# A change to a kernel

A Trainium2 kernel in Tile. Each change is traced through the code before it is run; then its result is given, and at the end why.

## The inputs

From the reference program:

~~~python
D_MODEL = 1024
BATCH = 1
SEQ = 2048
DEPTH = 1
CHUNK = 64
Q_BLOCK = 128
SB_HEADS = 16
SB_HEAD_DIM = 64
SB_WIDTH = SB_HEADS * SB_HEAD_DIM
CV_WIDTH = D_MODEL
CV_KERNEL = 31
LN_EPS = 1e-5
DEEPNORM_ALPHA = (2.0 * DEPTH) ** 0.25
DEEPNORM_BETA = (8.0 * DEPTH) ** -0.25
SPLIT_SIZES = (SB_WIDTH, SB_WIDTH, SB_WIDTH, SB_WIDTH, CV_WIDTH, CV_WIDTH, CV_WIDTH, D_MODEL, D_MODEL)
IN_WIDTH = sum(SPLIT_SIZES)
SPLIT_POINTS = tuple(int(i) for i in np.cumsum(SPLIT_SIZES)[:-1])
kernel_name = "stickbreak_conformer_gated_hybrid"
_first_inputs = setup_inputs
_narrow_inputs = setup_inputs
_drawn_inputs = setup_inputs
def setup_inputs(seed: int = 0) -> dict:
    key = jax.random.key(seed)
    ks = jax.random.split(key, 14)
    n = lambda kk, shape: jax.random.normal(kk, shape, dtype=jnp.float32)
    x = n(ks[0], (BATCH, SEQ, D_MODEL))
    ln_in_g = 1.0 + 0.02 * n(ks[1], (D_MODEL,))
    ln_in_b = 0.02 * n(ks[2], (D_MODEL,))
    w_in = n(ks[3], (DEPTH, D_MODEL, IN_WIDTH)) * D_MODEL ** -0.5
    w_sb_proj = n(ks[4], (DEPTH, SB_WIDTH, D_MODEL)) * (SB_WIDTH ** -0.5) * DEEPNORM_BETA
    conv_w = n(ks[5], (DEPTH, CV_KERNEL, CV_WIDTH)) * CV_KERNEL ** -0.5
    conv_b = 0.02 * n(ks[6], (DEPTH, CV_WIDTH))
    conv_ln_g = 1.0 + 0.02 * n(ks[7], (DEPTH, CV_WIDTH))
    conv_ln_b = 0.02 * n(ks[8], (DEPTH, CV_WIDTH))
    w_cv_proj = n(ks[9], (DEPTH, CV_WIDTH, D_MODEL)) * (CV_WIDTH ** -0.5) * DEEPNORM_BETA
    w_out = n(ks[10], (DEPTH, D_MODEL, D_MODEL)) * (D_MODEL ** -0.5) * DEEPNORM_BETA
    ln_post_g = 1.0 + 0.02 * n(ks[11], (DEPTH, D_MODEL))
    ln_post_b = 0.02 * n(ks[12], (DEPTH, D_MODEL))
    return {"x": x, "ln_in_g": ln_in_g, "ln_in_b": ln_in_b, "w_in": w_in,
            "w_sb_proj": w_sb_proj, "conv_w": conv_w, "conv_b": conv_b,
            "conv_ln_g": conv_ln_g, "conv_ln_b": conv_ln_b, "w_cv_proj": w_cv_proj,
            "w_out": w_out, "ln_post_g": ln_post_g, "ln_post_b": ln_post_b}
def setup_inputs(seed=0):
    import zlib
    import numpy as np
    out = dict(_first_inputs(seed))
    spreads = {}
    factors = {'ln_in_b': 2.759,
     'conv_b': 8.0,
     'conv_ln_g': 8.0,
     'conv_ln_b': 8.0,
     'ln_post_g': 2.829,
     'ln_post_b': 2.887}
    for name, (base, spread) in spreads.items():
        noise = np.random.default_rng([zlib.crc32(name.encode()), seed]).standard_normal(out[name].shape)
        drawn = base * np.exp(spread * noise) if base else spread * noise
        out[name] = __import__('jax').numpy.asarray(drawn.astype(out[name].dtype))
    for name, factor in factors.items():
        out[name] = (out[name] * factor).astype(out[name].dtype)
    return out
def setup_inputs(seed=0):
    out = dict(_narrow_inputs(seed))
    wider = {'conv_ln_g': 6.74, 'conv_ln_b': 7.01, 'ln_post_g': 3.18, 'ln_post_b': 3.18}
    for name, times in wider.items():
        mean = out[name].mean()
        out[name] = (mean + times * (out[name] - mean)).astype(out[name].dtype)
    return out
def setup_inputs(seed=0):
    import zlib
    import numpy as np
    out = dict(_drawn_inputs(seed))
    spreads = {}
    factors = {}
    for name, (base, spread) in spreads.items():
        noise = np.random.default_rng([zlib.crc32(name.encode()), seed]).standard_normal(out[name].shape)
        drawn = base * np.exp(spread * noise) if base else spread * noise
        out[name] = __import__('jax').numpy.asarray(drawn.astype(out[name].dtype))
    for name, factor in factors.items():
        out[name] = (out[name] * factor).astype(out[name].dtype)
    return out
~~~

## The kernel

This version passes the check below.

~~~python
from contextlib import ExitStack
import concourse.bass as bass
import concourse.tile as tile
from concourse import mybir
from concourse.masks import make_identity
from concourse._compat import with_exitstack
F32 = mybir.dt.float32
F32R = mybir.dt.float32r
AF = mybir.ActivationFunctionType
ALU = mybir.AluOpType
P = 128
S = 2048
D = 1024
KB = D // P
CH = 512
NCH = S // CH
HALF = 1024
NPAIR = 8
KW = 31
EPS = 1e-5
ALPHA = 2.0 ** 0.25
QS = 0.125
LOW = 10_000_000
NBW = 4
LEAD = 5.0
LAG = 3
I0 = 1
PACE = 0.8
NQ = 4
R0 = 17
R1 = 3
QW = 256
COL_Q, COL_K, COL_V, COL_Z, COL_CV, COL_CG, COL_ZC, COL_GS, COL_GC = [i * D for i in range(9)]
@with_exitstack
def layer_kernel(ctx: ExitStack, tc, x, w_in, w_sb, w_cv, w_out, vecs, cw, rows, out):
    nc = tc.nc
    PS = bass.MemoryType.PSUM
    ctx.enter_context(tc.manual_schedule(engines={mybir.EngineType.PE}))
    const = ctx.enter_context(tc.tile_pool(name="const", bufs=1))
    ident = const.tile([P, P], F32, name="ident")
    make_identity(nc, ident)
    ones = const.tile([P, P], F32, name="ones")
    nc.gpsimd.memset(ones, 1.0 / D)
    vec = const.tile([P, 5, KB], F32, name="vec")
    nc.sync.dma_start(out=vec, in_=vecs)
    g_in, b_in, c_b, c_g, c_lb = (vec[:, i, :] for i in range(5))
    cwt = const.tile([P, KB, KW], F32, name="cwt")
    nc.sync.dma_start(out=cwt, in_=cw)
    csum = const.tile([P, KB, (KW + 1) // 2], F32, name="csum")
    nc.vector.tensor_copy(out=csum, in_=cwt[:, :, KW - 1::-2])
    nc.vector.tensor_tensor(out=csum[:, :, :KW // 2], in0=csum[:, :, :KW // 2], in1=cwt[:, :, KW - 2::-2], op=ALU.add)
    mhalf = const.tile([P, 1], F32, name="mhalf")
    nc.gpsimd.memset(mhalf, -0.5)
    mrs = const.tile([P, S // P, 2], F32, name="mrs")
    def dram(shape, dt, name):
        return tc.dram_tile(shape, dt, name=name)
    def dma(dst, src):
        nc.sync.dma_start(out=dst.bitcast(F32) if dst.dtype == F32R else dst,
                          in_=src.bitcast(F32) if src.dtype == F32R else src)
    CM = [(c, m) for c in range(NCH) for m in range(KB)]
    asb = {(c, m): dram([P, CH], F32, f"asb{c}_{m}") for c, m in CM}
    acv = {(c, m): dram([P, CH], F32, f"acv{c}_{m}") for c, m in CM}
    mdr = {(c, m): dram([P, CH], F32, f"mdr{c}_{m}") for c, m in CM}
    pdr = {(c, m): dram([P, CH], F32, f"pdr{c}_{m}") for c, m in CM}
    qdr = {(c, m): dram([2, P, CH], F32R, f"qdr{c}_{m}") for c, m in CM}
    kdr = {(c, m): dram([2, P, CH], F32R, f"kdr{c}_{m}") for c, m in CM}
    vdr = {(c, m, a): dram([P, 4, P], F32R, f"vdr{c}_{m}_{a}") for c, m in CM for a in (0, 1)}
    gat = {(c, m, e): dram([P, CH], F32, f"gat{c}_{m}{e}") for c, m in CM for e in ("s", "c", "z", "b", "u")}
    mud = {c: dram([P, CH], F32, f"mud{c}") for c in range(NCH)}
    xdr = {(c, e): dram([P, KB, CH], F32R, f"xdr{c}_{e}") for c in (2, 3) for e in (0, 1)}
    ydr = {(h, m): dram([P, 2, HALF // 2], F32, f"ydr{h}_{m}") for h in (0, 1) for m in range(KB)}
    ydq = {(h, m): dram([P, 2, HALF // 2], F32, f"ydq{h}_{m}") for h in (0, 1) for m in range(KB)}
    def split(src, hi, lo):
        nc.scalar.activation(hi, src, AF.Copy)
        nc.vector.tensor_tensor(out=lo, in0=src, in1=hi.bitcast(F32), op=ALU.subtract)
    def rsqrt_eps(dst, var, n):
        nc.gpsimd.tensor_scalar(out=dst, in0=var, scalar1=EPS, scalar2=None, op0=ALU.add)
        nc.gpsimd.tensor_tensor(out=dst, in0=dst, in1=mhalf.to_broadcast([P, n]), op=ALU.pow)
    xa = ctx.enter_context(tc.tile_pool(name="xa", bufs=2))
    wp = ctx.enter_context(tc.tile_pool(name="wp", bufs=2))
    sg_p = ctx.enter_context(tc.tile_pool(name="sg", bufs=2))
    cv_p = ctx.enter_context(tc.tile_pool(name="cv", bufs=1))
    sm = ctx.enter_context(tc.tile_pool(name="sm", bufs=4))
    mm_p = ctx.enter_context(tc.tile_pool(name="mmp", bufs=2, space=PS))
    tp_p = ctx.enter_context(tc.tile_pool(name="tpp", bufs=2, space=PS))
    def st(dt=F32):
        return sg_p.tile([P, CH], dt, name="st", tag="st", bufs=7)
    def tpt():
        return tp_p.tile([P, CH], F32, name="tp")
    def load_w(src, col):
        hi = wp.tile([P, KB, P], F32R, name="whi", bufs=2)
        lo = wp.tile([P, KB, P], F32R, name="wlo", bufs=2)
        for g in range(2):
            ks = slice(g * 4, g * 4 + 4)
            raw = wp.tile([P, 4, P], F32, name="wraw", bufs=2)
            nc.sync.dma_start(out=raw, in_=src[col // P][:, ks])
            split(raw, hi[:, ks], lo[:, ks])
        return hi, lo
    class Fill:
        def __init__(self):
            self.pieces = []
            self.blocks = []
            self.later = []
        def add(self, cost, fn):
            self.pieces.append((cost, fn))
            for e in self.later:
                e[0] -= 1
            due = [e[1] for e in self.later if e[0] <= 0]
            self.later = [e for e in self.later if e[0] > 0]
            self.pieces += due
        def delay(self, n, cost, fn):
            self.later.append([n, (cost, fn)])
        def weights(self, n):
            if n < len(self.blocks) and "w" not in self.blocks[n]:
                self.blocks[n]["w"] = load_w(*self.blocks[n]["src"])
        def parts(self, src, col, xs, use):
            b = {"src": (src, col)}
            me = len(self.blocks)
            self.blocks.append(b)
            def chunk(c, acts):
                box = {}
                def piece(g):
                    if g == 0:
                        self.weights(me)
                        box["ps"] = mm_p.tile([P, CH], F32, name="mm")
                    wh, wl = b["w"]
                    xh, xl = acts()
                    for kb in (2 * g, 2 * g + 1):
                        for n, (l, r) in enumerate(((wh, xh), (wh, xl), (wl, xh))):
                            nc.tensor.matmul(box["ps"], lhsT=l[:, kb], rhs=r[kb], start=(kb == 0 and n == 0),
                                             stop=(kb == KB - 1 and n == 2))
                    if g == 3:
                        with tc.high_priority(offset=500):
                            use(c, box["ps"])
                return [(1.3, lambda g=g: piece(g)) for g in range(4)]
            return [chunk(c, acts) for c, acts in xs], (0, lambda: self.weights(me + 1))
        def extend(self, pieces):
            for p_ in pieces:
                self.add(*p_)
        def soon(self, items, first=1, every=1):
            for k, p_ in enumerate(items):
                self.delay(first + every * k, *p_)
        def block(self, src, col, xs, use, after=None):
            chunks, nxt = self.parts(src, col, xs, use)
            for n, ((c, _), p_) in enumerate(zip(xs, chunks)):
                for g, piece in enumerate(p_):
                    self.add(*piece)
                    if n == 0 and g == 1:
                        self.add(*nxt)
                if after:
                    after(self, c)
        def pair(self, one, two, first=(), freed=((), ())):
            (a, na), (b, nb) = self.parts(*one), self.parts(*two)
            first = list(first)
            if first:
                self.extend(first[:4])
                for g in range(4):
                    self.extend([a[0][g], b[0][g]] + first[4 + 2 * g:6 + 2 * g])
                    if g == 0:
                        self.add(*na)
                for g in range(4):
                    self.extend([a[1][g]] + first[12 + 2 * g:14 + 2 * g])
            else:
                self.extend(a[0][:2] + [na] + a[0][2:])
                self.extend(b[0][:1])
                self.soon(freed[0])
                self.extend(b[0][1:])
                self.extend(a[1])
            self.extend(b[1][:1] + [nb])
            self.soon(freed[1])
            self.extend(b[1][1:])
    xt = {}
    def half(h):
        return (2 * h + 1, 2 * h)
    def xs(h):
        return [(c, lambda c=c: xt[c]) for c in half(h)]
    def prep(c):
        rows_ = []
        def load(j):
            rb = c * 4 + j
            bs = sm.tile([P, 2, 6], F32, name="bs")
            xr = [kv.tile([P, CH], F32, name="xr", tag="k2" if j < 2 else "v2", bufs=8) for _ in range(2)]
            for q in range(2):
                nc.sync.dma_start(out=xr[q], in_=x[rb * P:(rb + 1) * P, q * CH:(q + 1) * CH])
                nc.vector.bn_stats(out=bs[:, q], in_=xr[q])
            nc.vector.bn_aggr(out=mrs[:, rb], in_=bs)
            rsqrt_eps(mrs[:, rb, 1:2], mrs[:, rb, 1:2], 1)
            for q in range(2):
                nc.vector.tensor_scalar(out=xr[q], in0=xr[q], scalar1=mrs[:, rb, 0:1], scalar2=mrs[:, rb, 1:2],
                                        op0=ALU.subtract, op1=ALU.mult)
            rows_.append(xr)
        def turn(kb):
            xh, xl = xa_tile(xt, c)
            tp = tpt()
            for j in range(4):
                nc.tensor.transpose(out=tp[:, j * P:(j + 1) * P],
                                    in_=rows_[j][kb // 4][:, kb % 4 * P:(kb % 4 + 1) * P], identity=ident)
            f = st()
            nc.scalar.activation(f, tp, AF.Identity, scale=g_in[:, kb:kb + 1], bias=b_in[:, kb:kb + 1])
            split(f, xh, xl)
            if c >= 2:
                dma(xdr[c, 0][:, kb], xh)
                dma(xdr[c, 1][:, kb], xl)
        return [(0, lambda j=j: load(j)) for j in range(4)], [(0.44, lambda kb=kb: turn(kb)) for kb in range(KB)]
    def xa_tile(to, key):
        t = [xa.tile([P, CH], F32R, name=n, bufs=2 * KB) for n in ("xh", "xl")]
        hi, lo = to.setdefault(key, ([], []))
        hi.append(t[0])
        lo.append(t[1])
        return t
    def reprep(c):
        def load(kb):
            if kb == 0:
                xt.pop(c)
            for e, t in enumerate(xa_tile(xt, c)):
                dma(t, xdr[c, e][:, kb])
        return [(0, lambda kb=kb: load(kb)) for kb in range(KB)]
    def use_qk(dr, i):
        def use(c, ps):
            hi, lo = st(F32R), st(F32R)
            split(ps, hi, lo)
            dma(dr[c, i][0], hi)
            dma(dr[c, i][1], lo)
        return use
    def block_v(F, i, h):
        vs = {}
        def use(c, ps):
            vs[c] = st()
            nc.scalar.activation(vs[c], ps, AF.Copy)
        def turn(c):
            tp = tpt()
            for j in range(4):
                nc.tensor.transpose(out=tp[:, j * P:(j + 1) * P], in_=vs[c][:, j * P:(j + 1) * P], identity=ident)
            for a in range(2):
                t = st(F32R)
                tv = t.rearrange("p (b e d) -> p b e d", b=4, e=2)
                split(tp.rearrange("p (b e d) -> p b e d", b=4, e=2)[:, :, a], tv[:, :, a], tv[:, :, 1 - a])
                dma(vdr[c, i, a], tv.rearrange("p b e d -> p b (e d)"))
        F.block(w_in, COL_V + i * P, xs(h), use, after=lambda F, c: F.delay(3, 0.44, lambda: turn(c)))
    def silu_to(i, e):
        def use(c, ps):
            s = st()
            nc.scalar.activation(s, ps, AF.Sigmoid)
            nc.vector.tensor_tensor(out=s, in0=ps, in1=s, op=ALU.mult)
            dma(gat[c, i, e], s)
        return use
    def sig_to(i, e):
        def use(c, ps):
            s = st()
            nc.scalar.activation(s, ps, AF.Sigmoid)
            dma(gat[c, i, e], s)
        return use
    def even_odd(t):
        return t.rearrange("p (e n) -> p n e", e=2)
    def block_u(F, m, h):
        sg = {}
        def use_g(c, ps):
            sg[c] = sg_p.tile([P, CH], F32, name="gt", bufs=2)
            nc.scalar.activation(sg[c], ps, AF.Sigmoid)
        def use_v(c, ps):
            u = st()
            nc.vector.tensor_tensor(out=even_odd(u), in0=ps, in1=sg[c], op=ALU.mult)
            dma(gat[c, m, "u"], u)
            if c == 2 * h:
                slow.extend(conv(m, h))
        F.block(w_in, COL_CG + m * P, xs(h), use_g)
        F.block(w_in, COL_CV + m * P, xs(h), use_v)
    H0, H1 = (KW + 1) // 2, KW // 2
    ysum = {}
    HN = HALF // 2
    def conv(m, h):
        n = HN + H1
        def load():
            u = cv_p.tile([P, 2, HN + H0], F32, name="cu")
            for q in range(2):
                dma(u[:, :, q * 256:(q + 1) * 256], gat[2 * h + q, m, "u"].rearrange("p (e n) -> p e n", e=2))
            if h == 1:
                nc.gpsimd.memset(u[:, :, HN:HN + H1], 0.0)
            else:
                dma(u[:, :, HN:HN + H1], gat[2, m, "u"].rearrange("p (e n) -> p e n", e=2)[:, :, :H1])
            return u
        def run():
            u = load()
            for _ in range(4):
                yield
            d0 = cv_p.tile([P, n], F32, name="cd")
            y = cv_p.tile([P, 2, HN], F32, name="cy")
            u0, u1, y0, y1 = u[:, 0], u[:, 1], y[:, 0], y[:, 1]
            nc.vector.tensor_scalar(out=y1, in0=u1[:, :HN], scalar1=csum[:, m, 0:1], scalar2=c_b[:, m:m + 1],
                                    op0=ALU.mult, op1=ALU.add)
            yield
            def tap(dst, src, j, t, first):
                nc.vector.scalar_tensor_tensor(out=dst, in0=src[:, j:j + HN], scalar=t, in1=first, op0=ALU.mult, op1=ALU.add)
            for j in range(1, H0):
                tap(y1, u1, j, csum[:, m, j:j + 1], y1)
                yield
            nc.vector.tensor_tensor(out=d0, in0=u0[:, :n], in1=u1[:, :n], op=ALU.subtract)
            yield
            nc.vector.tensor_tensor(out=u1[:, :n - 1], in0=u0[:, 1:n], in1=u1[:, :n - 1], op=ALU.subtract)
            yield
            for j in range(H0):
                tap(y0, d0, j, cwt[:, m, KW - 1 - 2 * j:KW - 2 * j], y0 if j else y1)
                yield
            for j in range(H1):
                tap(y1, u1, j, cwt[:, m, KW - 2 - 2 * j:KW - 1 - 2 * j], y1)
                yield
            dma(ydr[h, m], y)
            if m == 0:
                ysum[h] = cv_p.tile([P, 2, HN], F32, name="ys")
                nc.vector.tensor_copy(out=ysum[h], in_=y)
            else:
                nc.vector.tensor_tensor(out=ysum[h], in0=ysum[h], in1=y, op=ALU.add)
        return [run()]
    def conv_mean(h):
        def mean(c):
            ps, mu = tpt(), st()
            nc.tensor.matmul(ps, lhsT=ones, rhs=ysum[h][:, :, c % 2 * 256:c % 2 * 256 + 256], start=True, stop=True)
            nc.scalar.activation(mu, ps, AF.Copy)
            dma(mud[c], mu)
        return [lambda c=c: mean(c) for c in half(h)]
    def conv_ln(c):
        nb = CH // P
        box = {}
        hs = slice(c % 2 * 256, c % 2 * 256 + 256)
        h = c // 2
        def copied(ps):
            dst = sg_p.tile([P, CH], F32, name="mu", bufs=1)
            nc.scalar.activation(dst, ps, AF.Copy)
            return dst
        def s2(m):
            y = st()
            dma(y.rearrange("p (e n) -> p e n", e=2), ydr[h, m][:, :, hs])
            nc.vector.tensor_tensor(out=y, in0=y, in1=box["mu"], op=ALU.subtract)
            dma(ydq[h, m][:, :, hs], y.rearrange("p (e n) -> p e n", e=2))
            nc.scalar.activation(y, y, AF.Square)
            if m == 0:
                box["sq"] = sg_p.tile([P, CH], F32, name="sum", bufs=1)
                nc.vector.tensor_copy(out=box["sq"], in_=y)
            else:
                nc.vector.tensor_tensor(out=box["sq"], in0=box["sq"], in1=y, op=ALU.add)
        def m1():
            box["mu"] = sg_p.tile([P, CH], F32, name="mu", bufs=1)
            dma(box["mu"], mud[c])
        def m2():
            ps = tpt()
            for b in range(nb):
                nc.tensor.matmul(ps[:, b:b + 1], lhsT=box["sq"][:, b * P:(b + 1) * P], rhs=ones[:, 0:1], start=True, stop=True)
            v = sm.tile([P, nb], F32, name="var", bufs=2)
            nc.vector.tensor_copy(out=v, in_=ps[:, :nb])
            rsqrt_eps(v, v, nb)
            box["v"] = v
        def m3():
            ps = tpt()
            rb = st()
            nc.vector.tensor_copy(out=rb.rearrange("p (b r) -> p b r", b=nb), in_=box["v"].unsqueeze(2).to_broadcast([P, nb, P]))
            for b in range(nb):
                nc.tensor.matmul(ps[:, b * P:(b + 1) * P], lhsT=rb[:, b * P:(b + 1) * P], rhs=ident, start=True, stop=True)
            box["rs"] = copied(ps)
        def s3(m):
            y, s, z = st(), st(), st()
            dma(y.rearrange("p (e n) -> p e n", e=2), ydq[h, m][:, :, hs])
            dma(z, gat[c, m, "z"])
            nc.vector.tensor_tensor(out=y, in0=y, in1=box["rs"], op=ALU.mult)
            nc.scalar.activation(s, y, AF.Sigmoid, scale=c_g[:, m:m + 1], bias=c_lb[:, m:m + 1])
            nc.scalar.activation(y, y, AF.Identity, scale=c_g[:, m:m + 1], bias=c_lb[:, m:m + 1])
            nc.vector.tensor_tensor(out=y, in0=y, in1=s, op=ALU.mult)
            nc.vector.tensor_tensor(out=z, in0=even_odd(y), in1=z, op=ALU.mult)
            dma(acv[c, m], z)
        wait = [lambda: None] * 3
        return ([m1] + wait + [(lambda m=m: s2(m)) for m in range(KB)] + wait + [m2] + wait + [m3]
                + [(lambda m=m: s3(m)) for m in range(KB)])
    def attention(at, kv, lg_p, pv_p):
        dd = at.tile([P, HALF + 1], F32, name="dd", bufs=1)
        nc.gpsimd.memset(dd, 0.0)
        nc.vector.tensor_copy(out=dd[:, 1:129], in_=ident)
        zero = at.tile([P, 1], F32, name="zero", bufs=1)
        nc.gpsimd.memset(zero, 0.0)
        def head(i, a, h):
            k2, v2, qd, ql = {}, {}, {}, {}
            chunks = half(h)
            def load():
                for c in chunks:
                    qs = slice(a * 64, a * 64 + 64)
                    qd[c] = kv.tile([P, CH], F32R, name="qd", bufs=4)
                    for e in range(2):
                        dma(qd[c][e * 64:e * 64 + 64], qdr[c, i][0][qs])
                    ql[c] = kv.tile([64, CH], F32R, name="ql", bufs=4)
                    dma(ql[c], qdr[c, i][1][qs])
                for c in ([1, 0, 2, 3] if h == 0 else [3, 2]):
                    k2[c] = kv.tile([P, CH], F32R, name="k2", bufs=8)
                    for e in range(2):
                        dma(k2[c][e * 64:e * 64 + 64], kdr[c, i][e][qs])
                    v2[c] = kv.tile([P, 4, P], F32R, name="v2", bufs=8)
                    dma(v2[c], vdr[c, i, a])
            po = {}
            steps = []
            for qc in (2 * chunks[0] + 1, 2 * chunks[0], 2 * chunks[1] + 1, 2 * chunks[1]):
                r0 = qc * QW
                pieces = [(r0, HALF), (HALF, S)] if h == 0 else [(r0, S)]
                prev = {}
                for pi, (lo, hi) in enumerate(pieces):
                    steps.append(make_step(i, a, qc, lo, hi, pi == 0, pi == len(pieces) - 1, k2, v2, qd, ql, po, prev,
                                           load if not steps else None))
            return steps
        def make_step(i, a, qc, lo, hi, diag, last, k2, v2, qd, ql, po, prev, load):
            c, q = qc // 2, qc % 2
            hs = slice(a * 64, a * 64 + 64)
            ls = slice(64 - a * 64, 128 - a * 64)
            tiles = {}
            items_l = []
            for j in range(2):
                s0 = lo + (j * P if diag else 0)
                segs = []
                s = s0
                while s < hi:
                    e = min(hi, (s // CH + 1) * CH)
                    segs.append((s, e))
                    s = e
                for n, (s, e) in enumerate(segs):
                    def fn(j=j, s0=s0, s=s, e=e, first=(n == 0), end=(n == len(segs) - 1)):
                        if load and first and j == 0:
                            load()
                        if first:
                            nb = at.tile([P, HALF + 1], F32, name="nb", bufs=NBW)
                            be = at.tile([P, HALF], F32, name="be", bufs=2)
                            tiles[j] = nb, be
                            if diag:
                                nc.gpsimd.memset(nb[:, 0:1], 0.0)
                            else:
                                nc.gpsimd.tensor_copy(out=nb[:, 0:1], in_=prev[j])
                        nb, be = tiles[j]
                        w = e - s
                        kc, ko = s // CH, s % CH
                        js = slice(q * QW + j * P, q * QW + (j + 1) * P)
                        lg = lg_p.tile([P, CH], F32, name="lg")
                        nc.tensor.matmul(lg[:, :w], lhsT=qd[c][:, js], rhs=k2[kc][:, ko:ko + w], start=True, stop=False)
                        nc.tensor.matmul(lg[:, :w], lhsT=ql[c][:, js], rhs=k2[kc][0:64, ko:ko + w], start=False, stop=True)
                        o = s - s0
                        nc.scalar.activation(nb[:, 1 + o:1 + o + w], lg[:, :w], AF.Sigmoid, scale=-QS)
                        nc.scalar.activation(be[:, o:o + w], lg[:, :w], AF.Sigmoid, scale=QS)
                        if end:
                            w = hi - s0
                            n = w if last else w + 1
                            nc.vector.tensor_tensor_scan(
                                out=nb[:, :n], data0=nb[:, :n], data1=dd[:, :n] if diag else zero.to_broadcast([P, n]),
                                initial=1.0, op0=ALU.mult, op1=ALU.add)
                            if not last:
                                prev[j] = nb[:, w:w + 1]
                            nc.vector.tensor_tensor(out=nb[:, :w], in0=nb[:, :w], in1=be[:, :w], op=ALU.mult)
                    items_l.append((0.43 * (e - s) / CH, fn))
            items_t = []
            nt = (hi - lo) // 256
            for t in range(nt):
                box = {}
                def turn(t=t, box=box):
                    tp = tpt()
                    at_ = 0
                    box["mm"] = []
                    for sb in (1, 0):
                        off = t * 256 + sb * P
                        o0 = at_
                        for j in range(2):
                            if diag and j * P > off:
                                continue
                            so = off - (j * P if diag else 0)
                            nc.tensor.transpose(out=tp[:, at_:at_ + P], in_=tiles[j][0][:, so:so + P], identity=ident)
                            at_ += P
                        box["mm"].append((lo + off, o0, at_ - o0))
                    th = at.tile([P, CH], F32R, name="th", bufs=2)
                    tl = at.tile([P, CH], F32R, name="tl", bufs=2)
                    with tc.high_priority(offset=500):
                        split(tp[:, :at_], th[:, :at_], tl[:, :at_])
                    box["t"] = th, tl
                def pv(t=t, box=box):
                    if c not in po:
                        po[c] = pv_p.tile([P, CH], F32, name="pv")
                    o = po[c][:, q * QW:(q + 1) * QW]
                    for n, (s, o0, w) in enumerate(box["mm"]):
                        lv = v2[s // CH][:, (s % CH) // P]
                        for e, tt in enumerate(box["t"]):
                            nc.tensor.matmul(o[:, :w], lhsT=lv, rhs=tt[:, o0:o0 + w],
                                             start=(diag and t == 0 and n == 0 and e == 0),
                                             stop=(last and t == nt - 1 and n == 1 and e == 1))
                    if last and t == nt - 1 and q == 0:
                        with tc.high_priority(offset=500):
                            done(i, a, c, po.pop(c), hs, ls)
                items_t.append(((0.33 if diag and t == 0 else 0.44, turn), (0.33 if diag and t == 0 else 0.44, pv)))
            return items_l, items_t
        def done(i, a, c, ps, hs, ls):
            s, g, z = st(), st(), st()
            nc.scalar.activation(s[hs], ps[ls], AF.Copy)
            dma(z[hs], gat[c, i, "b"][hs])
            nc.vector.tensor_tensor(out=g[hs], in0=ps[hs], in1=s[hs], op=ALU.add)
            nc.vector.tensor_tensor(out=g[hs], in0=g[hs], in1=z[hs], op=ALU.mult)
            dma(asb[c, i][hs], g[hs])
        return head
    def weave_attention(steps):
        ls = []
        pos = 0
        for n, (li, ti) in enumerate(steps):
            for k, it in enumerate(li):
                ls.append((pos + k * len(ti) / len(li) - LEAD, n, it))
            pos += len(ti)
        outl, np_ = [], 0
        queue = []
        pos = 0
        tile_of = []
        for n, (li, ti) in enumerate(steps):
            for t, (turn, pv) in enumerate(ti):
                while np_ < len(ls):
                    p, m, it = ls[np_]
                    if not (m <= n or (p <= pos and 2 * (m + 1) <= 2 * n + NBW)):
                        break
                    outl.append((n, m, it))
                    np_ += 1
                if len(queue) == 2:
                    outl.append((n, n, queue.pop(0)))
                outl.append((n, n, turn))
                queue.append(pv)
                pos += 1
        return outl + [(n, n, it) for it in queue]
    acts = {}
    def load_acts(key, src, c):
        def load(m):
            hi, lo = xa_tile(acts, key)
            raw = st()
            dma(raw, src[c, m])
            split(raw, hi, lo)
        return [(0, lambda m=m: load(m)) for m in range(KB)]
    def branch(n, h):
        def use_s(m):
            def use(c, ps):
                g = st()
                dma(g, gat[c, m, "s"])
                nc.vector.tensor_tensor(out=g, in0=ps, in1=g, op=ALU.mult)
                dma(pdr[c, m], g)
            return use
        def use_c(m):
            def use(c, ps):
                g, a = st(), st()
                dma(g, gat[c, m, "c"])
                dma(a, pdr[c, m])
                nc.vector.tensor_tensor(out=g, in0=ps, in1=g, op=ALU.mult)
                nc.vector.tensor_tensor(out=g, in0=g, in1=a, op=ALU.add)
                dma(mdr[c, m], g)
            return use
        src, use = (w_sb, use_s) if n == "s" else (w_cv, use_c)
        return [(src, m * P, [(c, lambda c=c: acts[n, c]) for c in half(h)], use(m)) for m in range(KB)]
    srcs = {"s": asb, "c": acv, "m": mdr}
    def run(F, blks, freed):
        F.pair(*blks[:2])
        for b in blks[2:-2]:
            F.block(*b)
        F.pair(*blks[-2:], freed=freed)
    def loads(n, h):
        return [load_acts((n, c), srcs[n], c) for c in half(h)]
    def fill_qkv(F, h, i, first=None):
        one = (w_in, COL_K + i * P, xs(h), use_qk(kdr, i))
        two = (w_in, COL_Q + i * P, xs(h), use_qk(qdr, i))
        if first is not None:
            F.pair(one, two, first)
        else:
            F.block(*one)
            F.block(*two)
        block_v(F, i, h)
        F.delay(9, 0, lambda: ready.__setitem__((h, i), True))
    ready = {}
    slow = []
    F = Fill()
    n_done = [0]
    marks = []
    pace = [0]
    def newest():
        return next((i for i in reversed(nc.cur_bb.bb.instructions) if i.engine == mybir.EngineType.DVE), None)
    def slow_step():
        marks.append(newest())
        pace[0] += PACE
        if not slow or pace[0] < 1:
            pace[0] = min(pace[0], 1.0)
            return
        pace[0] -= 1
        with tc.high_priority(offset=-800), tc.issue_after(marks[max(0, len(marks) - 1 - LAG)]):
            while slow and next(slow[0], slow) is slow:
                slow.pop(0)
    def emit_fill(to):
        while n_done[0] < min(to, len(F.pieces)):
            cost, fn = F.pieces[n_done[0]]
            fn()
            n_done[0] += 1
            if cost > 1:
                slow_step()
    with ExitStack() as s2:
        kv = s2.enter_context(tc.tile_pool(name="kv", bufs=2))
        at = s2.enter_context(tc.tile_pool(name="at", bufs=2))
        lg_p = s2.enter_context(tc.tile_pool(name="lgp", bufs=2, space=PS))
        pv_p = s2.enter_context(tc.tile_pool(name="pvp", bufs=2, space=PS))
        head = attention(at, kv, lg_p, pv_p)
        blocks = {"z": (COL_Z, "b"), "c": (COL_ZC, "z"), "g": (COL_GS, "s"), "h": (COL_GC, "c")}
        def args(h, e, m):
            col, dst = blocks[e]
            return w_in, col + m * P, xs(h), (silu_to if e in "zc" else sig_to)(m, dst)
        def other(h, e, m):
            if e == "u":
                block_u(F, m, h)
            else:
                F.block(*args(h, e, m))
        steps, spans = [], []
        norm = conv_mean(1) + conv_ln(3) + conv_ln(2)
        preps = {c: prep(c) for c in range(NCH)}
        for h in (1, 0):
            (rows1, turn1), (rows0, turn0) = preps[2 * h + 1], preps[2 * h]
            if h:
                F.extend(rows1)
                F.add(0, lambda: [F.weights(n) for n in (0, 1)])
                F.extend(rows0)
                fill_qkv(F, h, 0, turn1 + turn0)
            else:
                fill_qkv(F, h, 0, ())
            begin = len(F.pieces) + (6 if h else 0)
            if spans:
                spans.append((spans[-1][1], begin))
            others = [(e, m) for m in range(KB) for e in ("uch" if h else "ucgh")]
            for i in range(NPAIR):
                last = i == NPAIR - 1
                if last:
                    tail = [args(h, *others.pop()), args(h, *others.pop())]
                    if h:
                        F.soon(preps[1][0], 2, 3)
                        F.soon(preps[0][0], R0, R1)
                other(h, "z", i)
                if not last:
                    fill_qkv(F, h, i + 1)
                for _ in range(3 if h else 4):
                    if not others:
                        break
                    other(h, *others.pop(0))
                    if h == 0 and i >= I0:
                        for q in range(NQ):
                            if norm:
                                F.delay(1 + 2 * q, 0.1, norm.pop(0))
                if last:
                    F.pair(*tail, freed=(preps[1][1], preps[0][1]) if h else (reprep(3), reprep(2)))
            end = len(F.pieces)
            if h == 0:
                run(F, [args(1, "g", m) for m in range(KB)], loads("s", 1))
                run(F, branch("s", 1), loads("c", 1))
                run(F, branch("c", 1), ((), ()))
                end = len(F.pieces) - 40
            np_ = NPAIR - 1 if h else NPAIR
            spans += [(begin + (end - begin) * i // np_, begin + (end - begin) * (i + 1) // np_) for i in range(np_)]
            for i in range(NPAIR):
                for a in range(2):
                    steps += [((0 if h else NPAIR) + i, st_) for st_ in head(i, a, h)]
        pair_of = [p_ for p_, _ in steps]
        items = weave_attention([st_ for _, st_ in steps])
        work = {}
        for n, _, (cost, _) in items:
            work[pair_of[n]] = work.get(pair_of[n], 0) + cost
        seen = {}
        at_fill = 0
        for n, own, (cost, fn) in items:
            p_ = pair_of[n]
            lo, hi = spans[p_]
            k = seen.get(p_, 0)
            seen[p_] = k + cost
            at_fill = max(at_fill, lo + int((hi - lo) * k / work[p_]))
            emit_fill(at_fill)
            o_ = pair_of[own]
            while (1 - o_ // NPAIR, o_ % NPAIR) not in ready:
                at_fill = n_done[0] + 1
                emit_fill(at_fill)
            fn()
    with ExitStack() as s2:
        cp = s2.enter_context(tc.tile_pool(name="cp", bufs=1))
        mo_p = s2.enter_context(tc.tile_pool(name="mo", bufs=4, space=PS))
        bc = cp.tile([P, 4, D], F32, name="bc")
        woh = cp.tile([P, KB, D], F32R, name="woh")
        wol = cp.tile([P, KB, D], F32R, name="wol")
        def load_out(kb):
            raw = cv_p.tile([P, 2 * (HN + H0)], F32, name="raw", tag="cu")[:, :D]
            nc.sync.dma_start(out=raw, in_=w_out[kb * P:(kb + 1) * P, :])
            split(raw, woh[:, kb], wol[:, kb])
        def load_rows():
            nc.sync.dma_start(out=bc, in_=rows.unsqueeze(0).to_broadcast([P, 4, D]))
            for q in range(2):
                nc.scalar.activation(bc[:, q], bc[:, q], AF.Copy, scale=ALPHA)
        F.delay(50, 0, load_rows)
        for kb in range(KB):
            F.delay(6 + 7 * kb, 0, lambda kb=kb: load_out(kb))
        def output(F, c, freed):
            def unit(j, z, q, g, box):
                def fn():
                    rb = c * 4 + j
                    mh, ml = acts["m", c]
                    js = slice(j * P, (j + 1) * P)
                    if q == 0 and g == 0:
                        z.append(cv_p.tile([P, D], F32, name="z", tag="cy") if j % 2 else cp.tile([P, D], F32, name="z"))
                        nc.sync.dma_start(out=z[0], in_=x[rb * P:(rb + 1) * P, :])
                        nc.vector.tensor_scalar(out=z[0], in0=z[0], scalar1=mrs[:, rb, 0:1], scalar2=mrs[:, rb, 1:2],
                                                op0=ALU.subtract, op1=ALU.mult)
                        nc.vector.tensor_tensor(out=z[0], in0=z[0], in1=bc[:, 0], op=ALU.mult)
                        nc.vector.tensor_tensor(out=z[0], in0=z[0], in1=bc[:, 1], op=ALU.add)
                    if g == 0:
                        box["ps"] = mo_p.tile([P, CH], F32, name="mo")
                    ps = box["ps"]
                    qs = slice(q * CH, (q + 1) * CH)
                    for kb in (2 * g, 2 * g + 1):
                        for n, (a, b) in enumerate(((mh, woh), (mh, wol), (ml, woh))):
                            nc.tensor.matmul(ps, lhsT=a[kb][:, js], rhs=b[:, kb, qs], start=(kb == 0 and n == 0),
                                             stop=(kb == KB - 1 and n == 2))
                    if g < 3:
                        return
                    zs = z[0][:, qs]
                    nc.vector.tensor_tensor(out=zs, in0=ps, in1=zs, op=ALU.add)
                    if q == 0:
                        z.append(sm.tile([P, 2, 6], F32, name="bs"))
                    nc.vector.bn_stats(out=z[1][:, q], in_=zs)
                    if q == 1:
                        finish(rb, *z)
                return fn
            def finish(rb, z, bs):
                mv = sm.tile([P, 2], F32, name="mv")
                nc.vector.bn_aggr(out=mv, in_=bs)
                rsqrt_eps(mv[:, 1:2], mv[:, 1:2], 1)
                nc.vector.tensor_scalar(out=z, in0=z, scalar1=mv[:, 0:1], scalar2=mv[:, 1:2],
                                        op0=ALU.subtract, op1=ALU.mult)
                nc.vector.tensor_tensor(out=z, in0=z, in1=bc[:, 2], op=ALU.mult)
                nc.vector.tensor_tensor(out=z, in0=z, in1=bc[:, 3], op=ALU.add)
                nc.sync.dma_start(out=out[rb * P:(rb + 1) * P, :], in_=z)
            for j in range(4):
                z = []
                for q in range(2):
                    box = {}
                    for g in range(4):
                        F.add(1.3, unit(j, z, q, g, box))
                        if j == 3 and q == 1 and g == 0:
                            F.soon(freed)
        norm = conv_mean(0) + conv_ln(1) + conv_ln(0)
        for k in range(len(norm)):
            F.delay(8 + 2 * k, 0.1, norm[k])
        for l in loads("s", 0):
            F.extend(l)
        run(F, branch("s", 0), loads("m", 1))
        output(F, 3, loads("c", 0)[0])
        output(F, 2, loads("c", 0)[1])
        run(F, branch("c", 0), loads("m", 0))
        output(F, 1, ())
        output(F, 0, ())
        assert not F.later
        emit_fill(len(F.pieces))
def kernel(**inputs):
    import numpy as np
    import concourse.bacc as bacc
    from concourse.bass_utils import run_bass_kernel_spmd
    def chan(v):
        return v.reshape(KB, P).T
    def wblocks(w):
        return w.reshape(KB, P, -1, P).transpose(2, 1, 0, 3)
    a = {n: np.asarray(v) for n, v in inputs.items()}
    ins = {
        "x": a["x"][0, ::-1],
        "w_in": wblocks(a["w_in"][0]),
        "w_sb": wblocks(a["w_sb_proj"][0]),
        "w_cv": wblocks(a["w_cv_proj"][0]),
        "w_out": a["w_out"][0],
        "vecs": np.stack([chan(a["ln_in_g"]), chan(a["ln_in_b"]), chan(a["conv_b"][0]), chan(a["conv_ln_g"][0]),
                          chan(a["conv_ln_b"][0])], axis=1),
        "cw": a["conv_w"][0].T.reshape(KB, P, KW).transpose(1, 0, 2),
        "rows": np.stack([a["ln_in_g"], a["ln_in_b"], a["ln_post_g"][0], a["ln_post_b"][0]]),
    }
    ins = {n: np.ascontiguousarray(v) for n, v in ins.items()}
    nc = bacc.Bacc("TRN2", target_bir_lowering=False, num_devices=1)
    args = [nc.dram_tensor(f"in_{n}", v.shape, mybir.dt.from_np(v.dtype), kind="ExternalInput").ap() for n, v in ins.items()]
    args.append(nc.dram_tensor("out_0", (S, D), F32, kind="ExternalOutput").ap())
    with tile.TileContext(nc) as tc:
        layer_kernel(tc, *args)
    r = run_bass_kernel_spmd(nc, [{f"in_{n}": v for n, v in ins.items()}], core_ids=[0])
    return np.ascontiguousarray(r.results[0]["out_0"][::-1])[None]
~~~

## The check

Each version is built for the chip and then run in the instruction-level simulator with its race detector on. The run must end, and the outputs must be finite and agree with the reference within bounds. A version can fail by a data race, a semaphore race, a deadlock, NaN or inf, wrong values, a read of memory that it has not written, or a refusal by the build. The simulator fills memory that was never written with NaN and refuses most reads of bytes that still belong to an earlier tile. Tile gives a tile its slot at its first write; tiles of one tag take their slots in the order in which the code first writes them, while other ready work may be reordered; a deadlock over slots is found when the kernel is built.

## Change 1, to the kernel above

~~~diff
--- before.py
+++ after.py
@@ -26,7 +26,14 @@
 LAG = 3
 I0 = 1
 PACE = 0.8
-NQ = 4
+NQ = 3
+W1 = 6
+W0 = 3
+N1 = 2
+O0 = 20
+O1 = 5
+B0 = 62
+N0 = 12
 R0 = 17
 R1 = 3
 QW = 256
@@ -113,7 +120,7 @@
         def weights(self, n):
             if n < len(self.blocks) and "w" not in self.blocks[n]:
                 self.blocks[n]["w"] = load_w(*self.blocks[n]["src"])
-        def parts(self, src, col, xs, use):
+        def parts(self, src, col, xs, use, *by):
             b = {"src": (src, col)}
             me = len(self.blocks)
             self.blocks.append(b)
@@ -123,6 +130,7 @@
                     if g == 0:
                         self.weights(me)
                         box["ps"] = mm_p.tile([P, CH], F32, name="mm")
+                        box["by"] = [load(c) for load in by]
                     wh, wl = b["w"]
                     xh, xl = acts()
                     for kb in (2 * g, 2 * g + 1):
@@ -131,7 +139,7 @@
                                              stop=(kb == KB - 1 and n == 2))
                     if g == 3:
                         with tc.high_priority(offset=500):
-                            use(c, box["ps"])
+                            use(c, box["ps"], *box["by"])
                 return [(1.3, lambda g=g: piece(g)) for g in range(4)]
             return [chunk(c, acts) for c, acts in xs], (0, lambda: self.weights(me + 1))
         def extend(self, pieces):
@@ -140,8 +148,8 @@
         def soon(self, items, first=1, every=1):
             for k, p_ in enumerate(items):
                 self.delay(first + every * k, *p_)
-        def block(self, src, col, xs, use, after=None):
-            chunks, nxt = self.parts(src, col, xs, use)
+        def block(self, src, col, xs, use, *by, after=None):
+            chunks, nxt = self.parts(src, col, xs, use, *by)
             for n, ((c, _), p_) in enumerate(zip(xs, chunks)):
                 for g, piece in enumerate(p_):
                     self.add(*piece)
@@ -366,7 +374,7 @@
             nc.vector.tensor_tensor(out=y, in0=y, in1=s, op=ALU.mult)
             nc.vector.tensor_tensor(out=z, in0=even_odd(y), in1=z, op=ALU.mult)
             dma(acv[c, m], z)
-        wait = [lambda: None] * 3
+        wait = [lambda: None] * (W1 if h else W0)
         return ([m1] + wait + [(lambda m=m: s2(m)) for m in range(KB)] + wait + [m2] + wait + [m3]
                 + [(lambda m=m: s3(m)) for m in range(KB)])
     def attention(at, kv, lg_p, pv_p):
@@ -528,24 +536,29 @@
             split(raw, hi, lo)
         return [(0, lambda m=m: load(m)) for m in range(KB)]
     def branch(n, h):
-        def use_s(m):
-            def use(c, ps):
-                g = st()
-                dma(g, gat[c, m, "s"])
-                nc.vector.tensor_tensor(out=g, in0=ps, in1=g, op=ALU.mult)
-                dma(pdr[c, m], g)
+        def gate(m):
+            def load(c):
+                g = sg_p.tile([P, CH], F32, name="gt", bufs=2)
+                dma(g, gat[c, m, n])
+                return g
+            return load
+        def other(m):
+            def load(c):
+                a = st()
+                dma(a, pdr[c, m])
+                return a
+            return load
+        def use(m):
+            def use(c, ps, g, *a):
+                o = st()
+                nc.vector.tensor_tensor(out=o, in0=ps, in1=g, op=ALU.mult)
+                for a_ in a:
+                    nc.vector.tensor_tensor(out=o, in0=o, in1=a_, op=ALU.add)
+                dma((mdr if a else pdr)[c, m], o)
             return use
-        def use_c(m):
-            def use(c, ps):
-                g, a = st(), st()
-                dma(g, gat[c, m, "c"])
-                dma(a, pdr[c, m])
-                nc.vector.tensor_tensor(out=g, in0=ps, in1=g, op=ALU.mult)
-                nc.vector.tensor_tensor(out=g, in0=g, in1=a, op=ALU.add)
-                dma(mdr[c, m], g)
-            return use
-        src, use = (w_sb, use_s) if n == "s" else (w_cv, use_c)
-        return [(src, m * P, [(c, lambda c=c: acts[n, c]) for c in half(h)], use(m)) for m in range(KB)]
+        src, bys = (w_sb, [gate]) if n == "s" else (w_cv, [gate, other])
+        return [(src, m * P, [(c, lambda c=c: acts[n, c]) for c in half(h)], use(m)) + tuple(b(m) for b in bys)
+                for m in range(KB)]
     srcs = {"s": asb, "c": acv, "m": mdr}
     def run(F, blks, freed):
         F.pair(*blks[:2])
@@ -643,8 +656,9 @@
             end = len(F.pieces)
             if h == 0:
                 run(F, [args(1, "g", m) for m in range(KB)], loads("s", 1))
+                F.soon([(0.1, it) for it in conv_mean(0) + conv_ln(1) + conv_ln(0)], N0, N1)
                 run(F, branch("s", 1), loads("c", 1))
-                run(F, branch("c", 1), ((), ()))
+                run(F, branch("c", 1), loads("s", 0))
                 end = len(F.pieces) - 40
             np_ = NPAIR - 1 if h else NPAIR
             spans += [(begin + (end - begin) * i // np_, begin + (end - begin) * (i + 1) // np_) for i in range(np_)]
@@ -677,16 +691,16 @@
         woh = cp.tile([P, KB, D], F32R, name="woh")
         wol = cp.tile([P, KB, D], F32R, name="wol")
         def load_out(kb):
-            raw = cv_p.tile([P, 2 * (HN + H0)], F32, name="raw", tag="cu")[:, :D]
+            raw = cv_p.tile([P, 2 * (HN + H0)], F32, name="raw", tag="cu")[:, :D] if kb % 2 else cv_p.tile([P, D], F32, name="raw", tag="ys")
             nc.sync.dma_start(out=raw, in_=w_out[kb * P:(kb + 1) * P, :])
             split(raw, woh[:, kb], wol[:, kb])
         def load_rows():
             nc.sync.dma_start(out=bc, in_=rows.unsqueeze(0).to_broadcast([P, 4, D]))
             for q in range(2):
                 nc.scalar.activation(bc[:, q], bc[:, q], AF.Copy, scale=ALPHA)
-        F.delay(50, 0, load_rows)
+        F.delay(B0, 0, load_rows)
         for kb in range(KB):
-            F.delay(6 + 7 * kb, 0, lambda kb=kb: load_out(kb))
+            F.delay(O0 + O1 * kb, 0, lambda kb=kb: load_out(kb))
         def output(F, c, freed):
             def unit(j, z, q, g, box):
                 def fn():
@@ -735,11 +749,6 @@
                         F.add(1.3, unit(j, z, q, g, box))
                         if j == 3 and q == 1 and g == 0:
                             F.soon(freed)
-        norm = conv_mean(0) + conv_ln(1) + conv_ln(0)
-        for k in range(len(norm)):
-            F.delay(8 + 2 * k, 0.1, norm[k])
-        for l in loads("s", 0):
-            F.extend(l)
         run(F, branch("s", 0), loads("m", 1))
         output(F, 3, loads("c", 0)[0])
         output(F, 2, loads("c", 0)[1])
~~~

### Trace

1. Hunks in order.
- Constants: `NQ` 4→3; new `W1=6, W0=3, N1=2, O0=20, O1=5, B0=62, N0=12`.
- `parts` and `block` take `*by` loaders, run them at `g == 0` into `box["by"]`, and hand the tiles to `use` at `g == 3`.
- `conv_ln`: `wait` is 6 pieces for h=1, 3 for h=0.
- `branch`: the gate goes into tag `gt` (bufs 2) and `pdr` into `st` (bufs 7), both at `g == 0`; the result goes into a new `st` tile `o`.
- h==0 tail: the half-0 norm (`ysum[0]`, `mud`, `ydr`, `ydq`, `acv`) is scheduled after the "g" run; `loads("s", 0)` becomes `freed` of `branch("c", 1)` (`asb`, tags `xh`/`xl`).
- `load_out`: even kb uses tag `ys`; new delays for it and `load_rows`.
- The old norm and `loads("s", 0)` in the last phase are removed.

2. Half-1 norm count. One `conv_ln` now has 1+6+8+6+1+6+1+8 = 37 items, so `norm` holds 2+74 = 76. For h=0, `others` has 32 entries, less 2 for the tail. Trips i=0..6 pop 4 each and i=7 pops 2. From i=1 on that gives 24+2 = 26 pop points × 3 = 78 ≥ 76. Item 76, `s3(7)` of chunk 2, is placed at point 26, inside i=7, long before `loads("c", 1)` reads `acv`. Nothing is dropped. `mean` reads `ysum[1]` from i=1 on, the same point as before, because `I0` is unchanged.

3. `gt` slots under the pair order. `F.pair` without `first` emits a0, b0, a1, b1 whole. Only `weights` pieces and delayed items fall between them. Each gate tile is written at g0 and last read at g3 of its own chunk, so two slots suffice. The last `block_u` of h=0 (u7 is `others[28]`, popped in i=7) has consumed both `sg[c]` before any branch starts. `a` holds one `st` slot over four pieces. `s3` takes three, `done` three and `load_acts` one, and each of these is read and released within its own piece. No slot cycle forms.

4. Earlier reads of `gat` and `pdr`. `gat[c,m,"s"]` for half 1 comes from the "g" run before `branch("s", 1)`. `pdr[c,m]` comes from the whole "s" run before the matching "c" run. `o = ps*g`, then `o += a`, and the destination is `mdr` when `a` is non-empty. This matches the old arithmetic, with one PSUM input on VectorE.

5. Positions. Let E0 be the old `len(F.pieces)` before the "g" run.
- The "g" run adds 2×18+4×9 = 72 pieces plus 16 loads, ending at about E0+88.
- The half-0 norm has 2+28+28 = 58 items at delays 12, 14, …, 126 counted in `add` calls.
- The "s" run makes 72 adds and the "c" run makes 72. The last item is due at add 126 of 144, so `F.later` drains in time.
- The total after the "c" run is E0+88+72+16+72+16+58 = E0+322, and `end` = E0+282.

6. Is `ysum[0]` complete when `mean` is traced? `conv(7, 0)` joins `slow` a few pieces before the tail pair of i=7. One conv needs 4+1+15+2+16+15 = 53 yields plus the final section, at 0.8 per piece of cost above 1, so about 68 heavy pieces. In h=0 each trip adds one conv and about 8 blocks = 64 heavy pieces = 51 steps, a deficit of about 3 per conv.

For h=1 the u blocks come one per trip, the first at i=0 with 7 blocks per trip (56 heavy = 45 steps), a deficit of 9 per conv. `others` there has 22 entries after the tail, so u7 (index 21) is popped at i=7. The backlog is about 7×9 = 63 steps plus 54 for conv 7, or 117 steps. Before u0 of h=0 ends come the tail (16 heavy), qkv (24), z (8), qkv (24) and u (16), which is 88 heavy = 70 steps, leaving 47.

7. That leftover touches step 2: `mean` for half 1 is due at i=1 of h=0, after z, qkv and one u. From u0's end, c, g, h give 24 heavy, then 8+24+16 = 48, so 72 heavy = 58 steps ≥ 47. `ysum[1]` is complete with about 11 steps to spare.

8. Half-0 backlog. At u0's end it is 47+54 = 101 steps. Each of the seven later trips nets +54−51.2 ≈ +3, giving about 121 at u7's end. After u7 (index 28) come c7 (8 heavy), the tail (16), the "g" run (64) and 12 adds of the "s" run (11 heavy, one `weights` piece). That is 99 heavy = 79 steps, and 79 < 121.

9. The estimate decides the outcome, so the h=1 backlog is recounted. u0 ends and 54 steps are pending. Up to u1's end come c0, h0 (16 heavy), z (8), qkv (24) and u (16), which is 64 heavy, because `block_u` is two blocks. That corrects step 6: h=1 also gives 64 heavy = 51.2 steps per trip.

In h=0 a trip is z 8, qkv 24, u 16, c, g, h 24 = 72 heavy = 57.6 steps, a surplus. The last h=1 trip has no qkv.
- h=1: in a backlog a finished conv shares its step with the next conv's first section, so each later conv adds 53: the backlog at u6's end is 54+6×1.8 ≈ 65. At u7's end it is 65−32+53 = 86 (40 heavy).
- After 88 heavy, about 16 remain, so u0 of h=0 ends at about 69. Step 7 holds more easily.
- Six trips at −4.6 give about 41 at u6's end.
- The last trip has no qkv: 24+8+16 = 48 heavy = 38 steps, so 41−38+53 = 56 at u7's end.

The 79 steps available exceed 56. `conv(7, 0)` finishes about 30 heavy pieces before `mean`. Steps 6 and 8 are withdrawn.

10. `loads("s", 0)` reads `asb[1, m]` and `asb[0, m]`, which `done` writes in the attention items. `freed[0]` is scheduled after the first piece of b0 in the last pair. Counted from there: 3 (b0) + 4 (a1) + 2 + 3 = 12 adds, plus 16 loads. The norm ended at add 126, and this point is add about 132. The first load therefore sits about 27 pieces before the end, beyond `end = len − 40`. `at_fill` stays below `hi = end`, so these loads are traced in the final `emit_fill`, after every `done`. The reads follow their writers.

11. `xh`/`xl` slots (16 each). Chunk ("s",1) replaces ("c",3), whose last full reader is b0. Load k is due after k+1 further adds, and piece g reads kb 2g and 2g+1. Load 0 follows g1 and load 2 follows g3, so every slot's readers are traced earlier. The same holds for ("s",0) behind b1: `nb` counts as add 1, load 2 follows g2, and load 4 onward follow g3 in the next run. `branch("s", 0)` opens with chunk 1, and chunk 0 is first needed at a1, nine adds later, when all 8 are loaded.

12. `load_out` in tags `ys` and `cu` (bufs 1). `[P, 1024]` fp32 equals the size of `ysum`, so no space is added. `ysum[0]` is released after `mean`, and the last `cu` tile after conv 7. The delays are 20…55 and 62, all within the 72 adds of `branch("s", 0)`, so they precede `output(F, 3)`, which reads `woh` and `bc`. `acv` of half 0 is written before `loads("c", 0)`.

13. Weighing. No fault is certain. The riskiest new access is `mean` reading `ysum[0]` at delay `N0`. It is closed by the pacing in `slow_step`, 79 steps against about 56. Next are the `asb` reads, closed by `end = len(F.pieces) - 40`. The `st` slots held longer leave a small risk of a build deadlock. The version is expected to pass.

Verdict before the run: it passes the check (chance of passing: 70 in 100).

### Result

The version passed the check.

## Why change 1 passed

A near version deadlocked:

~~~text
DeadlockException: Deadlock detected!
Tile z_28972 (needed by I-28973, InstDMACopy from kernel.py::701) is waiting for a slot of tag 'cy' of pool 'cv' (bufs=1); all of that tag's slots are held by z_28816.
Tile z_28904 (needed by I-28905, InstDMACopy from kernel.py::701) is waiting for a slot of tag 'z' (without tag= or offset=, a tile's tag is its name) of pool 'cp' (bufs=1); all of that tag's slots are held by z_28696.
Tile mu_28383 (needed by I-28384, InstActivation from kernel.py::330) is waiting for a slot of tag 'mu' (without tag= or offset=, a tile's tag is its name) of pool 'sg' (bufs=1); all of that tag's slots are held by mu_27922.
[cut]
~~~

From that version to this one (the hunks that bear on the fault; 7 others are left out):

~~~diff
--- before.py
+++ after.py
@@ -26,8 +26,13 @@
 LAG = 3
 I0 = 1
-PACE = 0.85
+PACE = 0.8
 NQ = 3
 W1 = 6
-N1 = 4
+W0 = 3
+N1 = 2
+O0 = 20
+O1 = 5
+B0 = 62
+N0 = 12
 R0 = 17
 R1 = 3
@@ -369,5 +375,5 @@
             nc.vector.tensor_tensor(out=z, in0=even_odd(y), in1=z, op=ALU.mult)
             dma(acv[c, m], z)
-        wait = [lambda: None] * W1
+        wait = [lambda: None] * (W1 if h else W0)
         return ([m1] + wait + [(lambda m=m: s2(m)) for m in range(KB)] + wait + [m2] + wait + [m3]
                 + [(lambda m=m: s3(m)) for m in range(KB)])
@@ -646,6 +657,6 @@
             if h == 0:
                 run(F, [args(1, "g", m) for m in range(KB)], loads("s", 1))
+                F.soon([(0.1, it) for it in conv_mean(0) + conv_ln(1) + conv_ln(0)], N0, N1)
                 run(F, branch("s", 1), loads("c", 1))
-                F.soon([(0.1, it) for it in conv_mean(0) + conv_ln(1)], 2, N1)
                 run(F, branch("c", 1), loads("s", 0))
                 end = len(F.pieces) - 40
@@ -739,5 +750,4 @@
                         if j == 3 and q == 1 and g == 0:
                             F.soon(freed)
-        F.soon([(0.1, it) for it in conv_ln(0)], 2, 4)
         run(F, branch("s", 0), loads("m", 1))
         output(F, 3, loads("c", 0)[0])
~~~

The weak spot is tag `mu` (bufs=1), which each `conv_ln` takes twice: in `m1` and in `copied` under `m3`. The rule comes from the code and the check's slot order: two `conv_ln` lists must not interleave so that one takes the slot while the other still has to take it before the holder's last reader is traced, where that reader depends, by data or slot order, on work behind the waiting write.

Here one line keeps them serial: `F.soon([... conv_mean(0) + conv_ln(1) + conv_ln(0)], N0, N1)`. With `W0 = 3` it holds 2+28+28 = 58 items, due at adds 12…126 of 144. Chunk 0's `m1` follows chunk 1's `s3(7)`.

The near version used two calls at stride 4 with 37-item lists. Chunk 1's `m3` was due at add 2+4×30 = 122, but the "c" run has 72 adds. It therefore fell at add 50 of the last phase, and `s3` at 54…82. Chunk 0's `m1` took `mu` at add 2 and is read by `s2` until add 58.

The message shows this: mu_28383, an InstActivation, waits on mu_27922. The message is cut, so the closing edge is likely this: `s` of `s3(0)` needs `box["rs"]`, and chunk 0's `s2(6)` and `s2(7)` write their `st` tiles later in code order. The `z` and `cy` waits are likely downstream. That build gave no program. A chip run of this version: not run.

The trace in hindsight. The trace never checked tag `mu`, the real slot risk. Step 5's single list ending at add 126 of 144 closed it unnamed, so step 3's "No slot cycle forms" was only partly earned.
- Step 3, "Only `weights` pieces and delayed items fall between": attention items do too; none uses `gt`.
- Step 10, "plus 16 loads… about 27": 8+3 = 11 loads exist when `end` is set, and the first load is among the last 22 pieces, still under 40.
- Step 11, "`nb` counts as add 1, load 2 follows g2": `nb` precedes `soon`, so load 2 follows g3.
- Step 6's 56 heavy pieces per h=1 trip (true 64) and 64 per h=0 trip (true 72) were corrected in step 9.
- Step 5, "plus 16 loads": only 11 of a run's own loads are placed when it ends; the 5 left over from `reprep(2)` make up the count, so E0+88 and E0+322 still hold.

The pass settles the `st` deadlock doubt and the estimated `ysum[0]` margin.

To carry over. When delayed piece lists that share a bufs=1 tag are moved or re-paced, compute each item's due add across phase boundaries. Confirm that no list takes the slot while another list still has to take it before the holder's last reader is traced, where that reader depends, by data or slot order, on work behind the waiting write.
